# A change to a kernel

A Trainium2 kernel in Tile. Each change is traced through the code before it is run; then its result is given, and at the end why.

## The inputs

From the reference program:

~~~python
D_MODEL = 1024
BATCH = 1
SEQ = 512
DEPTH = 2
MIX_WIDTH = 2 * D_MODEL
HEAD_DIM = 64
BLOCK = 128
SWA_HEADS = (MIX_WIDTH // 4) // HEAD_DIM
SWA_KV_HEADS = SWA_HEADS // 4
SWA_WINDOW = 128
FOX_HEADS = (MIX_WIDTH // 4) // HEAD_DIM
SSM_HEAD_DIM = 64
SSM_HEADS = (MIX_WIDTH // 2) // SSM_HEAD_DIM
SSM_GROUPS = 2
SSM_STATE = 128
SSM_CONV = 4
SSM_CHUNK = 128
MEM_TOKENS = 256
MEM_HEADS = 4
MEM_HEAD_DIM = D_MODEL // MEM_HEADS
ROPE_THETA = 10000.0
EPS = 1e-6
NEG_INF = -1e30
SWA_W = SWA_HEADS * HEAD_DIM
SWA_KV_W = SWA_KV_HEADS * HEAD_DIM
FOX_W = FOX_HEADS * HEAD_DIM
SSM_W = SSM_HEADS * SSM_HEAD_DIM
SSM_BC_W = SSM_GROUPS * SSM_STATE
SSM_CONV_W = SSM_W + 2 * SSM_BC_W
IN_SPLITS = (SWA_W, SWA_KV_W, SWA_KV_W, SWA_W,
             FOX_W, FOX_W, FOX_W, FOX_HEADS, FOX_W,
             SSM_W, SSM_CONV_W, SSM_HEADS)
IN_W = SWA_W + 2 * SWA_KV_W + SWA_W + 4 * FOX_W + FOX_HEADS + SSM_W + SSM_CONV_W + SSM_HEADS
GRID_W = 64
CTX_LEN = 256
NA_HEADS = 6
def setup_inputs(seed=0):
    out = dict(first_inputs(seed))
    for name, value in second_inputs(seed + 1).items():
        if name != "x":
            out[name + "_2"] = value
    return out
def setup_inputs(seed=0):
    import zlib
    import numpy as np
    out = dict(_drawn_inputs(seed))
    spreads = {}
    factors = {'swa_sinks': 8.0,
     'ssm_norm_w': 2.934,
     'norm_xq_w': 8.0,
     'norm_mem_w': 8.0,
     'ctx_2': 2.879,
     'na_q_norm_2': 8.0,
     'na_k_norm_2': 8.0,
     'na_rpb_2': 6.704,
     'hg_norm_2': 2.961}
    for name, (base, spread) in spreads.items():
        noise = np.random.default_rng([zlib.crc32(name.encode()), seed]).standard_normal(out[name].shape)
        drawn = base * np.exp(spread * noise) if base else spread * noise
        out[name] = jnp.asarray(drawn.astype(out[name].dtype))
    for name, factor in factors.items():
        out[name] = (out[name] * factor).astype(out[name].dtype)
    return out
~~~

## The kernel

This version passes the check below. Parts that the changes do not touch are left out, as marked.

~~~python
import math
from contextlib import ExitStack, contextmanager
import numpy as np
import concourse.bass as bass
import concourse.tile as tile
from concourse import mybir
F32 = mybir.dt.float32
F32R = mybir.dt.float32r
BF = mybir.dt.bfloat16
I32 = mybir.dt.int32
U32 = mybir.dt.uint32
U8 = mybir.dt.uint8
AF = mybir.ActivationFunctionType
OP = mybir.AluOpType
AX = mybir.AxisListType
PSUM = bass.MemoryType.PSUM
P = 128
D = 1024
T = 512
KT = D // P
DEPTH = 2
NEG = -1.0e30
BIG = 1.0e37
EPS = 1e-6
O_QA, O_KA, O_VA, O_GA = 0, 512, 640, 768
O_QB, O_KB, O_VB, O_FB, O_GB = 1280, 1792, 2304, 2816, 2824
O_Z, O_XBC, O_DT = 3336, 4360, 5896
PAIR = [h for j in range(4) for h in (j, 4 + j)]
def _pieces(w, nf=1):
    k, n = w.shape
    c = nf * P
    return np.ascontiguousarray(w.reshape(k // P, P, n // c, c).transpose(2, 1, 0, 3).reshape(n // c, P, -1))
def _cols(v):
    return np.ascontiguousarray(v.reshape(-1, P).T)
def _bc(v):
    return np.ascontiguousarray(np.broadcast_to(v.reshape(1, -1), (P, v.size)))
def _heads(base, order, hd=64):
    return np.concatenate([np.arange(base + h * hd, base + (h + 1) * hd) for h in order])
def _const1():
# ... lines 40 to 54 left out
    c["sgn"] = np.tile(np.concatenate([-np.ones(8), np.ones(16)]).astype(f)[None], (P, 1))
# ... lines 56 to 60 left out
    rope = np.concatenate([np.tile(cos, (4, 1)), np.tile(np.concatenate([-sin, sin], 0), (2, 1))], 1)
    return c, b, np.ascontiguousarray(rope)
def _pack(c):
    off, o = {}, 0
    for k, v in c.items():
        off[k] = (o, v.shape[1])
        o += v.shape[1]
    return np.ascontiguousarray(np.concatenate(list(c.values()), 1)), off
def _layout(inp):
    g = {k: np.asarray(v) for k, v in inp.items()}
    A = {}
# ... lines 72 to 85 left out
    vec, vec2, c2 = {}, {}, {}
# ... lines 87 to 120 left out
NACOL = np.arange(64)
NA_WS = np.clip(NACOL - 8, 0, 48)
NA_KS = [0, 8, 24, 32]
LV = (1, 2, 4, 8, 16)
NAORD = np.concatenate([np.arange(16), np.arange(32, 48), np.arange(16, 32), np.arange(48, 64)])
# ... lines 126 to 149 left out
def _rpb(r):
    ci, ri = np.arange(P) // 8, np.arange(P) % 8
    u, rk = np.arange(48), np.arange(8)
    dr = rk[None, None, :] - ri[:, None, None] + 7
    dc = np.clip(u[None, :, None] - 16 - ci[:, None, None] + 15, 0, 30)
    return np.ascontiguousarray(r[:, dr, dc].transpose(1, 0, 2, 3).reshape(P, 6 * 384))
def _layout2(g, A, vec, cst):
# ... lines 157 to 164 left out
    for l in range(DEPTH):
# ... lines 166 to 187 left out
        for nm, key in (("q", "na_q_norm_2"), ("k", "na_k_norm_2")):
            vec[f"w{nm}{l}"] = np.ascontiguousarray(np.tile(g[key][l][NAORD], 2)[:, None])
        vec[f"hgn{l}"] = np.ascontiguousarray(np.tile(g["hg_norm_2"][l], 2)[:, None])
        vec[f"cw2{l}"] = np.ascontiguousarray(
            g["conv_w_2"][l].reshape(3, 2, P).transpose(2, 1, 0).reshape(P, 6))
EW = 11
FILL_NA = (0, 1) * 6
FILL_H = (1, (0, 1, 0, 1, 0, 1, 0), 1, 0)
def feat(x):
    return [x[:, k] for k in range(KT)]
class _K:
    def __init__(self, ctx, tc, A, off, boff):
        self.tc, self.nc, self.A = tc, tc.nc, A
        self.n = self.ns = 0
        self.off, self.boff = off, boff
        self.packs = {}
        self.queue, self.early, self.post = [], [], []
        self.side, self.due = iter(()), 0
        e = ctx.enter_context
        self.pools = {"one": e(tc.tile_pool(name="p_one", bufs=1)),
                      "y": e(tc.tile_pool(name="p_y", bufs=8, reuse_waits="tile"))}
        self.ps = e(tc.tile_pool(name="ps", bufs=1, space=PSUM))
        self.ps_bufs = {"g": 2, "s": 2, "t": 2, "o": 1, "a": 1}
    @contextmanager
    def scope(self, **bufs):
        self.ns += 1
        with ExitStack() as st:
            for nm, n in bufs.items():
                self.pools[nm] = st.enter_context(self.tc.tile_pool(name=f"p{self.ns}_{nm}", bufs=n, reuse_waits="tile"))
            yield
        for nm in bufs:
            del self.pools[nm]
    def nm(self, base="t"):
        self.n += 1
        return f"{base}_{self.n}"
    def tl(self, tag, shape, dt=F32):
        return self.pools[tag].tile(shape, dt, name=self.nm(tag), tag=tag)
    def one(self, name, shape, dt=F32):
        return self.pools["one"].tile(shape, dt, name=name, tag=name)
    def sm(self, name, shape, dt=F32):
        return self.pools["sm"].tile(shape, dt, name=self.nm(name), tag=name)
    def s1(self, name, shape, dt=F32):
        return self.pools["s1"].tile(shape, dt, name=self.nm(name), tag=name)
    def pt(self, tag, shape=None, dt=F32):
        return self.ps.tile(shape or [P, 512], dt, name=self.nm("ps" + tag), tag=tag, bufs=self.ps_bufs[tag])
    def pack(self, pool, *names):
        for n in names:
            t = self.pools[pool].tile([P, self.A[n].shape[1]], F32, name=n + "_sb", tag=n)
            self.nc.sync.dma_start(t, self.A[n])
            self.packs[n] = t
    def c(self, k):
        n, o, w = self.off[k]
        return self.packs[n][:, o:o + w]
    v = c
    def consts(self):
        nc = self.nc
        self.pack("one", "const2")
        self.idf = self.c("id")
        self.onesf = self.one("onesf", [P, P])
        nc.vector.memset(self.onesf, 1.0)
    def consts1(self):
        w = self.A["constb"].shape[1]
        cb = self.s1("cstb", [P, w], BF)
        self.nc.sync.dma_start(cb, self.A["constb"])
        self.pack("s1", "const1")
        self.pack("one", "vec2")
        self.band0b, self.bandb, self.causb, self.idb, selb = (cb[:, o:o + n] for o, n in self.boff.values())
        self.selb = selb[:72]
    def rsqrt(self, ss, n, scale, out=None):
        a = self.s1("rq_a", [P, 36])[:, :n]
        self.nc.vector.tensor_scalar(a, ss, scale, EPS, OP.mult, OP.add)
        return self.newton(a, n, out)
    def newton(self, a, n, out=None):
# ... lines 261 to 266 left out
        for it in range(3):
            t = self.s1("rq_t", [P, 36])[:, :n]
            v.tensor_tensor(t, y, y, OP.mult)
            v.tensor_tensor(t, t, h, OP.mult)
            y2 = out if (it == 2 and out is not None) else self.sm("rq_y", [P, 36])[:, :n]
            v.scalar_tensor_tensor(y2, t, 1.5, y, OP.add, OP.mult)
            y = y2
        return y
    def softplus(self, u, n):
        vec, act = self.nc.vector, self.nc.scalar
        e = self.s1("sp_e", [P, 96])[:, :n]
        vec.scalar_tensor_tensor(e, u, -1.0, u, OP.mult, OP.max)
        act.activation(e, e, AF.Exp, scale=-1.0)
        s = self.s1("sp_s", [P, 96])[:, :n]
        vec.tensor_scalar(s, e, 2.0, None, OP.add)
# ... lines 282 to 289 left out
        vec.scalar_tensor_tensor(t, t, 1.0, s, OP.add, OP.mult)
        vec.tensor_scalar(u, u, 0.0, None, OP.max)
        sp = self.s1("sp_o", [P, 96])[:, :n]
        vec.scalar_tensor_tensor(sp, t, 2.0, u, OP.mult, OP.add)
        return sp
    def enter(self, src, dst, w):
# ... lines 296 to 310 left out
        nc.vector.tensor_tensor(ss[:, :4], ss[:, :4], ss[:, 4:], OP.add)
        rs = self.rsqrt(ss[:, :4], 4, 1.0 / D)
        self.turned(xs, 4, dst, range(4), True)
        rb = self.row_of(rs, 4)
        self.early += [self.load(w[p]) for p in range(2)]
        self.turned(xs, 4, dst, range(4, KT), True)
        return rb
    def to_feat(self, src, nt, dst, tag):
        nc = self.nc
        xs = [[self.tl(tag, [P, 512]) for _ in range(2)] for _ in range(nt)]
        for s in range(2):
            for i in range(nt):
                nc.sync.dma_start(xs[i][s], src[i * P:(i + 1) * P, s * 512:(s + 1) * 512])
        self.turned(xs, nt, dst)
    def turned(self, xs, nt, dst, ks=range(KT), act=False):
        nc = self.nc
        for k in ks:
            ps = self.pt("t")[:, :nt * P]
            for i in range(nt):
                nc.tensor.transpose(ps[:, i * P:(i + 1) * P], xs[i][k // 4][:, (k % 4) * P:(k % 4 + 1) * P], self.idf)
            if k % 2 and not act:
                nc.vector.tensor_copy(dst[:, k], ps)
            else:
                nc.scalar.activation(dst[:, k], ps, AF.Copy)
    def sums(self, x, nt, w=None, tag="ac"):
        acc = None
        wait = None
        def push(k=None):
            nonlocal acc, wait
            if k is None and tag == "ac":
                return acc, wait
            if wait is not None and wait is not acc:
                self.nc.vector.tensor_tensor(acc, acc, wait, OP.add)
            if k is None:
                return (acc,)
            sq = self.tl(tag if acc is None else "t", [P, 512])[:, :nt * P]
            acc = sq if acc is None else acc
            self.nc.scalar.activation(sq, x[k], AF.Square, scale=1.0 if w is None else w[:, k:k + 1])
            wait = sq
        return push
    def all_sums(self, x, nt, tag="ac"):
        push = self.sums(x, nt, None, tag)
        for k in range(KT):
            push(k)
        return push()
    def over_features(self, pq, *sums):
        cols = [[c[:, i:i + P] for c in s] for s in sums for i in range(0, s[0].shape[-1], P)]
        mm = [(n, c[j]) for j in range(2) for n, c in enumerate(cols) if j < len(c)]
        for i, (n, c) in enumerate(mm):
            self.nc.tensor.matmul(pq[:, n:n + 1], c, self.onesf[:, :1], start=i == 0, stop=i == len(mm) - 1)
        return len(cols)
    def fold(self, *sums):
        pq = self.pt("t")
        n = self.over_features(pq, *sums)
        return self.rsqrt(pq[:, :n], n, 1.0 / D)
    def row_of(self, rs, nt, tag="t"):
        pb = self.pt("t")[:, :nt * P]
        for i in range(nt):
            self.nc.tensor.transpose(pb[:, i * P:(i + 1) * P], rs[:, i:i + 1].to_broadcast([P, P]), self.idf)
        rb = self.tl(tag, [P, 512])[:, :nt * P]
        self.nc.scalar.activation(rb, pb, AF.Copy)
        return rb
    def pair(self, tag, w):
        if w <= 256:
            hl = self.tl(tag, [P, 2, 256], F32R)
            return hl[:, 0, :w], hl[:, 1, :w]
        return self.tl(tag, [P, 512], F32R)[:, :w], self.tl(tag, [P, 512], F32R)[:, :w]
    def norm(self, x, nt, wcol, bcol=None, tag="h", keep=None, rb=None, ps=None):
        out = []
        for _ in self.norm_steps(out, x, nt, wcol, bcol, tag, keep, rb, ps):
            pass
        return out
    def norm_steps(self, out, x, nt, wcol, bcol=None, tag="h", keep=None, rb=None, ps=None):
        nc = self.nc
        if rb is None:
            rb = self.row_of(self.fold(self.all_sums(feat(x), nt) if ps is None else ps), nt)
            yield
        for k in range(KT):
            t = self.tl("t", [P, 512])[:, :nt * P]
# ... lines 390 to 400 left out
            out.append((hi, lo))
            yield
    def load(self, src):
        nc = self.nc
        w = src.shape[-1]
        raw = self.tl("wr", [P, 1024])[:, :w]
        nc.sync.dma_start(raw, src)
        hi = self.tl("wh", [P, 1024], F32R)[:, :w]
        nc.scalar.activation(hi, raw, AF.Copy)
        lo = self.tl("wl", [P, 1024], F32R)[:, :w]
        nc.vector.tensor_tensor(lo, raw, hi, OP.subtract)
        return hi, lo
    def ahead(self, src, *tiles):
        self.early += [self.load(src[p]) for p in tiles]
    def mm3(self, ps, a, b, first, last):
        t = self.nc.tensor
        t.matmul(ps, a[0], b[0], start=first, stop=False)
        t.matmul(ps, a[0], b[1], start=False, stop=False)
        t.matmul(ps, a[1], b[0], start=False, stop=last)
    def gemm(self, *args):
        for _ in self.steps(*args):
            pass
    def later(self, *args):
        g = self.steps(*args)
        self.queue.append(g)
        return g
    def fill(self, n=1):
        while n and self.queue:
            if next(self.queue[0], None) is None:
                self.queue.pop(0)
            else:
                n -= 1
    def aside(self):
        self.due += 1
        if self.due % 2 == 0:
            for _ in range(2):
                next(self.side, None)
    def until(self, g):
        while g in self.queue:
            self.fill()
        self.settle()
    def steps(self, src, tiles, sets, cb, nf=1, first=0):
        kk = len(sets[0])
        tiles = list(tiles)
# ... lines 445 to 450 left out
        for group in order:
# ... lines 452 to 455 left out
            for f in range(nf):
                fs = slice(f * P, (f + 1) * P)
                out = [self.pt("g")[:, :sets[s][0][0].shape[-1]] for p, s in group]
                for k in range(kk):
# ... lines 460 to 465 left out
            if group[-1][1] == (0 if first else len(sets) - 1):
                self.aside()
                yield True
    def gate(self, ps, out):
        t = self.tl("tg", [P, 512])[:, :ps.shape[-1]]
        self.nc.scalar.activation(t, ps, AF.Tanh, scale=0.5)
        self.nc.vector.scalar_tensor_tensor(out, t, 1.0, ps, OP.add, OP.mult)
    def hilo(self, src, tag):
        hi, lo = self.pair(tag, src.shape[-1])
        self.nc.scalar.activation(hi, src, AF.Copy)
        self.nc.vector.tensor_tensor(lo, src, hi, OP.subtract)
        return hi, lo
    def stacked(self, src, double):
        act, vec, pool = self.nc.scalar, self.nc.vector, self.nc.gpsimd
        lo_, up_ = slice(0, 64), slice(64, 128)
        if not double:
            o = [self.tl("f2", [P, 512], F32R) for _ in range(2)]
# ... lines 483 to 494 left out
    def scores(self, ps, q, k, last):
        self.nc.tensor.matmul(ps, q, k[0], start=False, stop=False)
        self.nc.tensor.matmul(ps, q, k[1], start=False, stop=last)
    def settle(self):
        while self.post:
            self.post.pop(0)()
    def tokens_later(self, *args):
        self.post.append(lambda: self.tokens(*args))
    def tokens(self, src, nt, dst):
        pp = self.pt("t")[:, :nt * P]
        for i in range(nt):
            self.nc.tensor.transpose(pp[:, i * P:(i + 1) * P], src[:, i * P:(i + 1) * P], self.idf)
        self.nc.scalar.activation(dst, pp.rearrange("p (i d) -> p i d", i=nt), AF.Copy)
    def add_to(self, x, *sums):
        def cb(f, s, ps):
            self.nc.vector.tensor_tensor(x[:, f], x[:, f], ps, OP.add)
            for push in sums:
                push(f)
        return cb
    def small_weights(self, l):
        raw = self.tl("tg", [P, 512])[:, :256]
        self.nc.sync.dma_start(raw, self.A[f"w_s{l}"])
        return raw
    def mixer1(self, l, x, ps, rb):
        nc = self.nc
        A = self.A
        ten, vec, act, pool = nc.tensor, nc.vector, nc.scalar, nc.gpsimd
# ... lines 522 to 526 left out
        V = []
        def cb_v(f, s, ps):
            t = self.tl("tg", [P, 512])
            act.activation(t, ps, AF.Copy)
            o = self.tl("f2", [P, 4, P])
            self.tokens_later(t, 4, o)
            V.append(o)
# ... lines 534 to 538 left out
        def cb_rope(f, s, ps):
            sw = self.tl("tg", [P, 512])
            for b in range(4):
                act.activation(sw[b * 32:(b + 1) * 32], ps[(b ^ 1) * 32:(b ^ 1) * 32 + 32], AF.Copy)
            o = self.tl("t", [P, 512])
            vec.tensor_tensor(o, ps, rope, OP.mult)
            pool.tensor_tensor(sw, sw, rops, OP.mult)
            vec.tensor_tensor(o, o, sw, OP.add)
            qk.append(self.stacked(o, not qk))
        def cb_gate(lst):
            def cb(f, s, ps):
                o = self.tl("f2", [P, 512])
                self.gate(ps, o)
                lst.append(o)
            return cb
# ... lines 554 to 655 left out
        sp, dst, nacs, rows = (got[n] for n in ("sp", "dst", "nacs", "rows"))
        self.side = self.adaln(l)
        kq = []
        def cb_keep(f, s, ps):
            kq.append(self.stacked(ps, f < 18))
# ... lines 661 to 784 left out
        def cb_y(f, s, ps):
            t = self.tl("tg", [P, 512])
            vec.tensor_tensor(t, ps, rb, OP.mult)
            pool.tensor_tensor(x[:, f], x[:, f], t, OP.add)
            push(f)
# ... lines 790 to 794 left out
        nc, A = self.nc, self.A
        vec, act = nc.vector, nc.scalar
# ... lines 797 to 804 left out
        rs = self.rsqrt(ss[:, :2], 2, 1.0 / D)
# ... lines 806 to 810 left out
        ten, vec, act = self.nc.tensor, self.nc.vector, self.nc.scalar
# ... lines 812 to 822 left out
    def memory_kv(self, l, mT, between):
        A = self.A
        act = self.nc.scalar
        kT, vm = [], []
        def cbk(f, s, ps):
            kT.append(self.hilo(ps, "f2"))
        def cbv(f, s, ps):
            if f % 2 == 0:
                vm.append(self.tl("f2", [P, 2, 2, P]))
            t = self.tl("tg", [P, 512])[:, :256]
            act.activation(t, ps, AF.Copy)
            self.tokens_later(t, 2, vm[-1][:, f % 2])
# ... lines 835 to 839 left out
    def memory1(self, l, x, mT, ps, cx):
        nc = self.nc
        A = self.A
        ten, vec, act = nc.tensor, nc.vector, nc.scalar
# ... lines 844 to 846 left out
        def cbq(f, s, ps):
            qT.append(self.hilo(ps, "f2"))
# ... lines 849 to 878 left out
    def final_norm(self, ps):
        nc = self.nc
        pq = self.pt("t")[:, :8]
        self.over_features(pq, *ps)
        rr = self.one("rfin", [P, 2, 4])
        a = self.s1("rq_a", [P, 36])[:, :8]
        m = self.s1("rq_m", [P, 8])
        nc.vector.tensor_scalar(m, pq, 1.0 / D, None, OP.mult)
        nc.vector.tensor_scalar(a[:, :4], m[:, :4], EPS, None, OP.add)
        nc.vector.scalar_tensor_tensor(a[:, 4:], a[:, :4], EPS, m[:, 4:], OP.mult, OP.add)
        self.newton(a, 8, rr.rearrange("p v i -> p (v i)"))
        return rr
    def softmax_rows(self, ss, n, scale):
        vec = self.nc.vector
        w = len(ss)
# ... lines 894 to 908 left out
        ten = self.nc.tensor
# ... lines 910 to 924 left out
        nc, A = self.nc, self.A
# ... lines 926 to 931 left out
        nc.scalar.activation(th, cc, AF.Tanh, scale=0.5)
# ... lines 933 to 968 left out
    def mod_cols(self, l, v, n, w):
        a = self.sm("mA", [P, 8])
        b = self.sm("mB", [P, 8])
        m = self.mod[l]
        self.nc.vector.scalar_tensor_tensor(a, m[:, n + 1, :, v], 1.0, w, OP.add, OP.mult)
        self.nc.vector.tensor_copy(b, m[:, n, :, v])
        return a, b
    def add_gated(self, l, n, x, cx, *sums):
        def cb(f, s, ps):
            dst = (x if s == 0 else cx)[:, f]
            self.nc.vector.scalar_tensor_tensor(dst, ps, self.mod[l][:, n, f, s:s + 1], dst, OP.mult, OP.add)
            if sums:
                sums[s](f)
        return cb
    def mixer2(self, l, x, cx, need, rows, prev):
        nc, A = self.nc, self.A
        ten, vec, act, pool = nc.tensor, nc.vector, nc.scalar, nc.gpsimd
# ... lines 986 to 1005 left out
        V = []
# ... lines 1007 to 1042 left out
            def cb(f, s, ps, f0=f0, raws=raws, pss=pss, ns=len(sets)):
                if s == 0:
                    raws.append(self.tl("e3", [P, 768]))
                n = 4 if s == 0 else 2
                act.activation(raws[-1][:, seg[s]], ps, AF.Copy)
                sq = self.tl("tg", [P, 512])[:, :n * P]
                act.activation(sq, raws[-1][:, seg[s]], AF.Square)
                for i in range(n):
                    c = (f - f0) * 12 + s * 8 + 2 * i
                    ten.matmul(pss[:, c:c + 2], sq[:, i * P:(i + 1) * P], self.c("ind2"),
                               start=f == f0 and s == 0 and i == 0, stop=f == f0 + 2 and s == ns - 1 and i == n - 1)
# ... lines 1054 to 1082 left out
        I, got = [], []
        def cbi(f, s, ps):
            if s == 0:
                I.append(self.tl("v", [P, 9, P]))
            n = 4 if s == 0 else 2
            t = self.tl("tg", [P, 512])[:, :n * P]
            act.activation(t, ps, AF.Copy)
            self.tokens_later(t, n, I[-1][:, 4 * s:4 * s + n])
        def hgrn_in(ft):
            self.hgrn_in(ft, vf, both, mine, got)
            return self.later(vf, [21 + ft], both, cbi)
        ready = [hgrn_in(0)]
        mix = []
        for hp in range(3):
            po = self.pt("o")
            G = self.tl("n", [P, 2, 384])
# ... lines 1099 to 1147 left out
        W = 768 if need else 512
# ... lines 1149 to 1151 left out
        def cbu(f, s, ps):
            if s == 0:
                uu[f - 24] = self.tl("e3", [P, 768])
            act.activation(uu[f - 24][:, seg[s]], ps, AF.Copy)
        def cbc(f, s, ps):
            k = f - 26
            w = ps.shape[-1]
            if s == 0:
                yy[k] = self.tl("e3", [P, 768])
            z = self.tl("xc", [P, 514])
            pool.memset(z[:, 0:w + 2:w + 1], 0.0)
            vec.tensor_tensor(z[:, 1:w + 1], ps, uu[k][:, seg[s]], OP.mult)
            d = yy[k][:, seg[s]]
            vec.tensor_scalar(d, z[:, 0:w], cw[:, k, 0:1], None, OP.mult)
            for j in (1, 2):
                vec.scalar_tensor_tensor(d, z[:, j:j + w], cw[:, k, j:j + 1], d, OP.mult, OP.add)
        def cbb(f, s, ps):
            d = yy[f - 28][:, seg[s]]
            vec.tensor_tensor(d, ps, d, OP.mult)
        def out_part(n, parts, *sums):
            sets = [[self.hilo(o[:, :512], "h") for o in parts]]
            if need:
                sets.append([self.hilo(o[:, 512:], "y") for o in parts])
            self.gemm(A[f"v_o{l}{n}"], range(4), sets, self.add_gated(l, 2, x, cx, *sums), 2)
# ... lines 1176 to 1215 left out
    def hgrn(self, l, ft, got, I, need, om):
        nc = self.nc
        ten, vec, act, pool = nc.tensor, nc.vector, nc.scalar, nc.gpsimd
        W = 768
        SW = 768 if need else 512
        ntl = SW // P
        q, K = got[0], got[1]
        F = self.tl("z2", [P, 2, 768])
        Q = self.tl("z2", [P, 2, 768])
        vec.tensor_scalar(K, K, BIG, None, OP.min)
        act.activation(F, K, AF.Ln, bias=1.0)
        act.activation(F, F, AF.Exp, scale=-1.0)
# ... lines 1228 to 1246 left out
        S = self.tl("n", [P, 768])[:, :64 * ntl].rearrange("p (a i t) -> p a i t", a=2, t=32)
# ... lines 1248 to 1250 left out
        def view(t, off, *dims):
            a = t[:]
            return bass.AP(tensor=a.tensor, offset=a.offset + off, ap=[list(a.ap[0])] + [list(d) for d in dims])
        def level(n, lhs, rhs):
            ps = [self.pt("s")[:, :ntl * n].rearrange("p (i t) -> p i t", t=n) for _ in range(2)]
            for i in range(ntl):
                for a in range(2):
                    for g in range(P // n):
                        t0 = i * P + g * n
                        ten.matmul(ps[a][g * n:(g + 1) * n, i], lhs(a, g, t0), rhs(a, g, t0), start=True, stop=True)
            return ps
        def merge(m):
            k_, q_ = view(K, 0, *dims(m, W)), view(Q, 0, *dims(m, SW))
            vec.tensor_tensor(k_, k_, view(F, m, (2 * m, W // (2 * m)), (768 - m, 2), (0, m)), OP.mult)
            vec.tensor_tensor(q_, q_, view(F, 768 + m, (2 * m, SW // (2 * m)), (-768 - m, 2), (0, m)), OP.mult)
            fd = ((768, 2), (2 * m, W // (2 * m)))
            vec.tensor_tensor(view(F, 0, *fd), view(F, 0, *fd), view(F, m, *fd), OP.mult)
        dims = lambda m, w: ((2 * m, w // (2 * m)), (768 + m, 2), (1, m))
        half = lambda a: slice(a * 64, a * 64 + 64)
        for mi, m in enumerate(LV):
            km = self.tl("f3", [P, 768])
# ... lines 1272 to 1279 left out
        for g in range(4):
            gs = slice(g * 32, g * 32 + 32)
            pool.tensor_copy(Sb[gs, :, :, gs], S[gs])
        for m in (32, 64):
            ps = level(m, lambda a, g, t0: K[half(a), g % 2, t0:t0 + m],
                       lambda a, g, t0: Q[half(a), 1 - g % 2, (o := t0 + (1 - 2 * (g % 2)) * m):o + m])
            for g in range(P // m):
                gs, qs = slice(g * m, g * m + m), slice((g ^ 1) * m, (g ^ 1) * m + m)
                for a in range(2):
                    act.activation(Sb[gs, a, :, qs], ps[a][gs], AF.Copy)
# ... lines 1290 to 1294 left out
        for rev in range(2):
            khn = self.tl("f3", [P, 6, P])
            for i0, i1 in ((0, 4), (4, 6)):
                pp = self.pt("t")
                for i in range(i0, i1):
                    ten.transpose(pp[:, (i - i0) * P:(i - i0 + 1) * P], K[:, rev, i * P:(i + 1) * P], self.idf)
                act.activation(khn[:, i0:i1].rearrange("p i c -> p (i c)"), pp[:, :(i1 - i0) * P], AF.Copy)
            pd = self.pt("s")
            for i in range(6):
                for a in range(2):
                    ten.matmul(pd[half(a), i * 64:(i + 1) * 64], khn[:, i, half(a)], I[:, i, half(a)], start=True, stop=True)
            order = (5, 4, 3, 2, 1, 0) if rev else (4, 5, 0, 1, 2, 3)
            for n, c in enumerate(order[:-1]):
# ... lines 1308 to 1336 left out
        vec.tensor_copy(ssh[:, :2 * ntl], pv[:, :2 * ntl])
        rs = self.rsqrt(ssh[:, :2 * ntl], 2 * ntl, 1.0 / 64)
        rx = sq.rearrange("p (i c) -> p i c", c=P)
        vec.tensor_copy(sq[:, :SW].rearrange("p (i d) -> p i d", d=64),
                        rs[:, :, None].to_broadcast([P, 2 * ntl, 64]))
        gate = got[3]
        for i0, i1 in ((0, 4), (4, 6)):
# ... lines 1344 to 1347 left out
            for i in range(i0, i1):
                ten.transpose(pb[:, (i - i0) * P:(i - i0 + 1) * P], rx[:, i], self.idf)
            o2 = osum[:, i0 * P:i1 * P]
            vec.scalar_tensor_tensor(o2, gate[:, i0 * P:i1 * P], 0.5, o2, OP.mult, OP.mult)
            vec.scalar_tensor_tensor(o2, o2, self.v(f"hgn{l}"), pb[:, :w], OP.mult, OP.mult)
        om.append(osum)
    def router(self, l, v, x, nt, tag):
        ten, vec = self.nc.tensor, self.nc.vector
# ... lines 1356 to 1359 left out
        pb = self.pt("t")[:, :16]
        for k in range(KT):
            ten.matmul(pb, b2[:, k:k + 1].to_broadcast([P, P]), wr[:, k, :16], start=k == 0, stop=k == KT - 1)
        vec.tensor_copy(y[:, 256:272], pb)
        vec.tensor_tensor(wr, wr, a2[:, :, None].to_broadcast([P, 8, 32]), OP.mult)
        squares = self.sums(feat(x), nt, None, "y")
        pl = self.pt(tag)[:, :nt * P]
        wait = []
        def push(k=None):
            if k is not None:
                squares(k)
                wait.append(k)
            if k is None or len(wait) == 6:
                for j in wait[:4]:
                    ten.matmul(pl[32 * (j % 4):32 * (j % 4) + 32], wr[:, j], x[:, j], start=j < 4, stop=j >= 4)
                del wait[:4]
            return None if k is not None else (squares(), pl, y)
        return push
    def route(self, l, v, x, nt, cap, state, got):
        nc = self.nc
        ten, vec, act = nc.tensor, nc.vector, nc.scalar
        W = nt * P
        sums, pl, wr = state
        lb = wr[:, 256:272]
        rs = self.fold(sums)
        lt = self.tl("t", [P, 512])[:, :W]
        act.activation(lt, pl, AF.Copy)
        yield
        pp = self.pt("t")[:, :W]
        for i in range(nt):
            ten.transpose(pp[:, i * P:(i + 1) * P], lt[:, i * P:(i + 1) * P], self.idf)
        lg = self.s1(f"lg{v}", [P, 4, 16])[:, :nt]
        vec.tensor_reduce(lg, pp.rearrange("p (i g e) -> p i e g", i=nt, g=4)[:, :, :16], AX.X, OP.add)
        vec.tensor_tensor(lg, lg, rs[:, :, None].to_broadcast([P, nt, 16]), OP.mult)
        vec.tensor_tensor(lg, lg, lb[:, None, :].to_broadcast([P, nt, 16]), OP.add)
        yield
        m = self.sm(f"rm{v}", [P, 4])[:, :nt]
        vec.tensor_reduce(m, lg, AX.X, OP.max)
        wide = self.s1(f"aff{v}", [P, 4, 32])[:, :nt]
        vec.memset(wide, 0.0)
        aff = wide[:, :, :16]
        vec.tensor_tensor(aff, lg, m[:, :, None].to_broadcast([P, nt, 16]), OP.subtract)
        act.activation(aff, aff, AF.Exp)
        vec.tensor_reduce(m, aff, AX.X, OP.add)
        vec.reciprocal(m, m)
        vec.tensor_tensor(aff, aff, m[:, :, None].to_broadcast([P, nt, 16]), OP.mult)
        for i in range(nt):
            g = 32 * (2 if v else i // 2)
            ten.matmul(self.pa[g:g + 32, (i % 2) * P:(i % 2 + 1) * P], wide[:, i], self.idf, start=True, stop=True)
        yield
        for i in range(nt):
            raw, row = self.tl("in", [P, D]), self.tl("row", [P, D])
            for s in range(2):
                pq = self.pt("s")
                for k in range(4):
                    ten.transpose(pq[:, k * P:(k + 1) * P], x[:, 4 * s + k, i * P:(i + 1) * P], self.idf)
                act.activation(row[:, s * 512:(s + 1) * 512], pq, AF.Copy, scale=rs[:, i:i + 1])
                act.activation(raw[:, s * 512:(s + 1) * 512], pq, AF.Copy)
            nc.gpsimd.dma_start(self.normed[v][i * P:(i + 1) * P, :], row)
            nc.gpsimd.dma_start(self.acc[v][i * P:(i + 1) * P, :], raw)
        gate = self.s1(f"gate{v}", [P, D])
        for s in range(2):
            pq = self.pt("t")
            for k in range(4):
                ten.transpose(pq[:, k * P:(k + 1) * P],
                              self.mod[l][:, 5, 4 * s + k, v:v + 1].to_broadcast([P, P]), self.idf)
            act.activation(gate[:, s * 512:(s + 1) * 512], pq, AF.Copy)
        if v == 0:
            self.misc = self.tl("y", [P, 512])
            nc.scalar.dma_start(self.misc[:, 256:384], self.A["flip"])
            val = self.misc[:96, 192:256]
            idx = self.s1("idx", [96, 64], U32)
            wk = self.tl("y", [96, 512])[:, :256]
            self.top = self.misc[:96, 128:192], val
            for n in range(8):
                r = slice(0, 96 if n < 4 and self.two else 64)
                c = slice(8 * n, 8 * n + 8)
                left = (wk if n else self.pa)[r]
                vec.max(val[r, c], left)
                vec.max_index(idx[r, c], val[r, c], left)
                if n < 7:
                    vec.match_replace(wk[r], val[r, c], left, -1.0)
        yield
        fi, val = self.top
        if v == 0:
            vec.tensor_copy(fi[:64], idx[:64])
            vec.tensor_scalar(fi[32:64], fi[32:64], 256.0, None, OP.add)
            if self.two:
                vec.tensor_copy(fi[64:, :32], idx[64:, :32])
        ne = P // cap
        ng = 16 // ne
        pgs = [self.pt("t")] + ([] if v else [self.pt("o")])
        pg = pgs[0]
        for h in range(1 if v else 2):
            p0 = 64 if v else 32 * h
            f_, v_ = (a[p0:p0 + 16, :cap] for a in (fi, val))
            one = self.idf[p0:p0 + 16]
            for r in range(ne):
                o = pgs[h][r * cap:(r + 1) * cap]
                ten.matmul(o[:, :ng], f_, one[:, p0 + r:p0 + 16:ne], start=True, stop=False)
                ten.matmul(o[:, 8:16], v_, one[:, p0 + r % 2:p0 + 16:2], start=False, stop=r > 0)
                if r == 0:
                    ten.matmul(o[:, 16:32], f_, one[:, p0:p0 + 16], start=False, stop=bool(v))
                    if v == 0:
                        ten.matmul(o[:, 32:48], v_, one[:, p0:p0 + 16], start=False, stop=True)
        gi = self.s1(f"gi{v}", [P, ng], U32)
        si = self.s1(f"si{v}", [cap, 16], U32)
        vw = self.s1(f"vw{v}", [P, 8])
        if v:
# ... lines 1469 to 1471 left out
        else:
            both, first, flip = self.misc[:, :112], self.misc[:, 112:128], self.misc[:, 256:384]
            vec.tensor_copy(both[:, :16], pg[:, :16])
            vec.tensor_copy(both[:, 64:80], pgs[1][:, :16])
            vec.tensor_copy(both[:64, 16:48], pg[:64, 16:48])
            vec.tensor_copy(both[:64, 80:112], pgs[1][:64, 16:48])
            pq = self.pt("t")
            ten.matmul(pq[:, :16], flip, both[:, 64:80], start=True, stop=True)
            ten.matmul(pq[:64, 16:48], flip[:64, :64], both[:64, 80:112], start=True, stop=True)
            for n, i0, v0, w, out in ((P, 0, 8, 8, gi), (64, 16, 32, 16, si)):
                a, b = (t[:n, i0:i0 + w] for t in (both, pq))
                va, vb = (t[:n, v0:v0 + w] for t in (both, pq))
                f = first[:n, :w]
                vec.tensor_tensor(f, va, vb, OP.is_ge)
                if n == P:
                    vec.tensor_tensor(vw, va, vb, OP.max)
                vec.tensor_tensor(a, a, b, OP.subtract)
                vec.tensor_tensor(a, a, f, OP.mult)
                vec.tensor_tensor(out, a, b, OP.add)
        got[v] = gi, si, vw, gate
    def ffn(self, l, x, cx, need, states):
        nc, A = self.nc, self.A
        ten, vec, act = nc.tensor, nc.vector, nc.scalar
# ... lines 1495 to 1497 left out
            ee = (2 * q, 2 * q + 1)
            if what == "gu":
                pieces += [A[f"{n}{l}"][2 * e + j] for j in range(2) for n in ("eg", "eu") for e in ee]
            else:
                pieces += [A[f"ed{l}"][2 * e + j] for j in range(2) for e in ee]
        spare = [x[:, :4], x[:, 4:], cx.rearrange("p (k h) c -> p k (h c)", h=2)]
        loaded = []
        def fetch():
            n = len(loaded) % (EW + len(spare))
            raw = self.tl("ew", [P, 4, 512]) if n < EW else spare[n - EW]
            nc.sync.dma_start(raw, pieces[len(loaded)].rearrange("p (k c) -> p k c", k=4))
            loaded.append(raw)
        nxt = [0]
        def eload():
            if nxt[0] == len(loaded):
                fetch()
            nxt[0] += 1
            return loaded[nxt[0] - 1]
        for _ in range(EW):
            fetch()
        streams = [(0, x, 4, 64)] + ([(1, cx, 2, 32)] if need else [])
        self.two = need
        got = {}
        run = [self.route(l, v, xs, nt, cap, states[v], got) for v, xs, nt, cap in streams]
        self.pa = self.pt("a")[:, :256]
        for i in range(6):
            for r in run if i > 2 or 1 else run:
                next(r, None)
        self.experts(l, acts, got, eload)
        if need:
            self.reload(x, cx)
    def gather(self, v, gi, n):
        row = self.tl("in", [P, D])
        self.nc.gpsimd.indirect_dma_start(row[:], None, self.normed[v][:, :],
                                          bass.IndirectOffsetOnAxis(ap=gi[:, n:n + 1], axis=0))
        return row
    def modulated(self, v, row):
        nc = self.nc
        o = self.tl("xg", [P, KT, P])
        a2, b2 = self.mods[v]
        for s in range(2):
            pq = self.pt("t")
            for k in range(4):
                nc.tensor.transpose(pq[:, k * P:(k + 1) * P], row[:, (4 * s + k) * P:(4 * s + k + 1) * P], self.idf)
            for k in range(4):
                d = 4 * s + k
                nc.scalar.activation(o[:, d], pq[:, k * P:(k + 1) * P], AF.Identity, scale=a2[:, d:d + 1], bias=b2[:, d:d + 1])
        return o
    def experts(self, l, acts, got, eload):
        nc = self.nc
        ten, vec, act, pool = nc.tensor, nc.vector, nc.scalar, nc.gpsimd
        self.mods = {v: self.mod_cols(l, v, 3, self.v(f"n2{l}")) for v in got}
        two = 1 in got
        rows, xg, hid = {}, {}, {}
        def fetch(q):
            for v in range(1 + (two and q % 2 == 0)):
                if q < 8:
                    rows[v, q] = self.gather(v, got[v][0], q // 2 if v else q)
        def inputs(q):
            for v in range(1 + (two and q % 2 == 0)):
                if q < 8:
                    xg[v, q] = xg[v, q + v] = self.modulated(v, rows.pop((v, q)))
        def hidden(q, v, g, u, n):
            th = self.tl("t", [P, 512])[:n]
            act.activation(th, g, AF.Tanh, scale=0.5)
            vec.scalar_tensor_tensor(th, th, 1.0, g, OP.add, OP.mult)
            if v:
# ... lines 1565 to 1569 left out
            for f in range(4):
                ten.transpose(pp[:, f, :n], th[:, f * P:(f + 1) * P], self.idf[:n, :n])
            h = self.tl(f"hid{v}", [P, 4, n])
            act.activation(h, pp[:, :, :n], AF.Copy)
            hid[v, q] = h
        def gate_up(q):
            pg, pu = self.pt("g"), self.pt("g")
            pv = self.pt("o") if two else None
            x0 = xg[0, q]
            for j in range(2):
                w = [[eload() for _ in range(2)] for _ in range(2)]
                if two:
                    for k in range(4):
                        d = 4 * j + k
# ... lines 1584 to 1598 left out
        def down(q):
            w = [[eload() for _ in range(2)] for _ in range(2)]
            if two:
                gi, si, val, gate = got[1]
                ps = self.pt("a")
                for f in range(4):
                    for j in range(2):
                        for e in range(2):
                            r = (2 * j + e) * 32
                            ten.matmul(ps[r:r + 32], hid[1, q][:, f, e * 32:(e + 1) * 32], w[j][e][:, f],
                                       start=f == 0, stop=f == 3)
                y = self.tl("row", [P, D])
                for j in range(2):
                    r = slice(j * 64, j * 64 + 64)
                    c = slice(j * 512, (j + 1) * 512)
                    vec.scalar_tensor_tensor(y[:64, c], ps[r], val[r, q:q + 1], gate[r, c], OP.mult, OP.mult)
                self.scatter(1, y, si, q, 32)
            gi, si, val, gate = got[0]
            y = self.tl("row", [P, D])
            for j in range(2):
                ps = self.pt("s")
                for f in range(4):
                    for e in range(2):
                        ten.matmul(ps[e * 64:(e + 1) * 64], hid[0, q][:, f, e * 64:(e + 1) * 64], w[j][e][:, f],
                                   start=f == 0, stop=f == 3)
                c = slice(j * 512, (j + 1) * 512)
                vec.scalar_tensor_tensor(y[:, c], ps, val[:, q:q + 1], gate[:, c], OP.mult, OP.mult)
            self.scatter(0, y, si, q, 64)
        fetch(0)
# ... lines 1628 to 1636 left out
    def scatter(self, v, y, si, q, n):
        for e in range(2):
            self.nc.gpsimd.indirect_dma_start(
                self.acc[v][:, :], bass.IndirectOffsetOnAxis(ap=si[:, 2 * q + e:2 * q + e + 1], axis=0),
                y[e * n:(e + 1) * n, :], None, compute_op=OP.add)
    def reload(self, x, cx):
        nc = self.nc
        ss = self.s1("ssr", [P, 6])
        for v, xs, nt, c0 in ((1, cx, 2, 0), (0, x, 4, 2)):
            for i in range(nt):
                row = self.tl("in", [P, D])
                nc.scalar.dma_start(row, self.acc[v][i * P:(i + 1) * P, :])
                j = self.tl("row", [P, D])
# ... lines 1650 to 1658 left out
    def block2(self, x, cx, rb, dram, out):
        self.rs2 = self.one("rs2", [P, 6])
        for l in range(DEPTH):
            need = l < DEPTH - 1
            with self.scope(v=3, z2=4, n=1, e3=5, sb=1, f3=9, h=16, t=5, tg=2, xc=1, wr=2, wh=2, wl=2, sm=2, s1=1):
                states = self.mixer2(l, x, cx, need, *rb)
            self.normed = [dram.tile([n, D], F32, name=f"normed{l}{n}", tag=f"n{n}") for n in ((T, 256) if need else (T,))]
            self.acc = [dram.tile([n, D], F32, name=f"acc{l}{n}", tag=f"a{n}") for n in (T, 256)] if need else [out]
            with self.scope(ew=EW, row=4, **{"in": 4}, xg=4, hid0=2, **({"hid1": 2} if need else {}), t=5, sm=2, s1=1):
                self.ffn(l, x, cx, need, states)
            rb = None, self.rs2
def tile_body(ctx, tc, A, off, boff, out):
    nc = tc.nc
    K = _K(ctx, tc, A, off, boff)
    dram = ctx.enter_context(tc.tile_pool(name="p_dram", bufs=1, space=bass.MemoryType.DRAM))
# ... lines 1674 to 1690 left out
def kernel(**inputs):
# ... lines 1692 to 1696 left out
    for name, a in layout.items():
        a = np.ascontiguousarray(a)
        arrays[f"in_{name}_dram"] = a
        aps[name] = nc.dram_tensor(f"in_{name}_dram", a.shape, mybir.dt.from_np(a.dtype), kind="ExternalInput").ap()
    out = nc.dram_tensor("out_0_dram", (T, D), F32, kind="ExternalOutput").ap()
# ... lines 1702 to 1707 left out
~~~

## The check

Each version is built for the chip and then run in the instruction-level simulator with its race detector on. The run must end, and the outputs must be finite and agree with the reference within bounds. A version can fail by a data race, a semaphore race, a deadlock, NaN or inf, wrong values, a read of memory that it has not written, or a refusal by the build. The simulator fills memory that was never written with NaN and refuses most reads of bytes that still belong to an earlier tile. Tile gives a tile its slot at its first write; tiles of one tag take their slots in the order in which the code first writes them, while other ready work may be reordered; a deadlock over slots is found when the kernel is built.

## Change 1, to the kernel above

~~~diff
--- before.py
+++ after.py
@@ -1403,20 +1403,43 @@
         vec.tensor_reduce(m, aff, AX.X, OP.add)
         vec.reciprocal(m, m)
         vec.tensor_tensor(aff, aff, m[:, :, None].to_broadcast([P, nt, 16]), OP.mult)
+        if v == 0:
+            self.wk = self.tl("y", [96, 512])[:, :256]
+        pa = self.pt("s")[:, :256]
         for i in range(nt):
             g = 32 * (2 if v else i // 2)
-            ten.matmul(self.pa[g:g + 32, (i % 2) * P:(i % 2 + 1) * P], wide[:, i], self.idf, start=True, stop=True)
+            ten.matmul(pa[g:g + 32, (i % 2) * P:(i % 2 + 1) * P], wide[:, i], self.idf, start=True, stop=True)
+        r = slice(64, 96) if v else slice(0, 64)
+        vec.tensor_copy(self.wk[r], pa[r])
         yield
-        for i in range(nt):
-            raw, row = self.tl("in", [P, D]), self.tl("row", [P, D])
+        def rows(i, tag, out, scale):
+            row = self.tl(tag, [P, D])
             for s in range(2):
                 pq = self.pt("s")
                 for k in range(4):
                     ten.transpose(pq[:, k * P:(k + 1) * P], x[:, 4 * s + k, i * P:(i + 1) * P], self.idf)
-                act.activation(row[:, s * 512:(s + 1) * 512], pq, AF.Copy, scale=rs[:, i:i + 1])
-                act.activation(raw[:, s * 512:(s + 1) * 512], pq, AF.Copy)
-            nc.gpsimd.dma_start(self.normed[v][i * P:(i + 1) * P, :], row)
-            nc.gpsimd.dma_start(self.acc[v][i * P:(i + 1) * P, :], raw)
+                act.activation(row[:, s * 512:(s + 1) * 512], pq, AF.Copy, scale=scale)
+            nc.gpsimd.dma_start(out[i * P:(i + 1) * P, :], row)
+        if v == 0:
+            self.misc = self.tl("y", [P, 512])
+            nc.scalar.dma_start(self.misc[:, 256:384], self.A["flip"])
+            val = self.misc[:96, 192:256]
+            idx = self.s1("idx", [96, 64], U32)
+            wk = self.wk
+            self.top = self.misc[:96, 128:192], val
+            for n in range(8):
+                r = slice(0, 96 if n < 4 and self.two else 64)
+                c = slice(8 * n, 8 * n + 8)
+                left = wk[r]
+                vec.max(val[r, c], left)
+                vec.max_index(idx[r, c], val[r, c], left)
+                if n < 7:
+                    vec.match_replace(wk[r], val[r, c], left, -1.0)
+        for i in range(nt):
+            rows(i, "row", self.normed[v], rs[:, i:i + 1])
+        yield
+        for i in range(nt):
+            rows(i, "in", self.acc[v], 1.0)
         gate = self.s1(f"gate{v}", [P, D])
         for s in range(2):
             pq = self.pt("t")
@@ -1424,21 +1447,6 @@
                 ten.transpose(pq[:, k * P:(k + 1) * P],
                               self.mod[l][:, 5, 4 * s + k, v:v + 1].to_broadcast([P, P]), self.idf)
             act.activation(gate[:, s * 512:(s + 1) * 512], pq, AF.Copy)
-        if v == 0:
-            self.misc = self.tl("y", [P, 512])
-            nc.scalar.dma_start(self.misc[:, 256:384], self.A["flip"])
-            val = self.misc[:96, 192:256]
-            idx = self.s1("idx", [96, 64], U32)
-            wk = self.tl("y", [96, 512])[:, :256]
-            self.top = self.misc[:96, 128:192], val
-            for n in range(8):
-                r = slice(0, 96 if n < 4 and self.two else 64)
-                c = slice(8 * n, 8 * n + 8)
-                left = (wk if n else self.pa)[r]
-                vec.max(val[r, c], left)
-                vec.max_index(idx[r, c], val[r, c], left)
-                if n < 7:
-                    vec.match_replace(wk[r], val[r, c], left, -1.0)
         yield
         fi, val = self.top
         if v == 0:
@@ -1519,9 +1527,8 @@
         self.two = need
         got = {}
         run = [self.route(l, v, xs, nt, cap, states[v], got) for v, xs, nt, cap in streams]
-        self.pa = self.pt("a")[:, :256]
         for i in range(6):
-            for r in run if i > 2 or 1 else run:
+            for r in run:
                 next(r, None)
         self.experts(l, acts, got, eload)
         if need:
~~~

### Trace

1. Hunks in order.
 - `route`, stage 3: `self.wk` is now a pool "y" tile `[96, 512]`, columns 0:256, made when `v == 0`. A local `pa` comes from PSUM tag "s" instead of `self.pa` from tag "a". A VectorE copy moves `pa[r]` to `self.wk[r]`, with r = 0:64 or 64:96.
 - `route`, stage 4: helper `rows` replaces the joint raw/row loop. The top-k block moves ahead of the row work and reads `wk` in SBUF on every trip. The `normed` rows (tag "row") follow, then a new `yield`, then the `acc` rows (tag "in") and `gate`.
 - The old top-k block after `gate` goes.
 - `ffn`: `self.pa` goes, and the loop condition becomes plain `run`.

2. Do six `next` calls still finish each generator? The yields now stand after `lt`, after `lg`, after the `wk` copy, after the `normed` rows and after `gate`, which makes five. The sixth `next` runs from `fi, val = self.top` to `got[v] = gi, si, vw, gate`. `for i in range(6)` gives exactly six, so `got` is complete before `self.experts`. The old code used five and left one spare; the spare is now spent.

3. Does `self.wk` exist, and is it filled, before each use? Each trip runs v=0 and then v=1.
 - Trip i=2: v=0 makes `self.wk` and copies rows 0:64; v=1 copies rows 64:96.
 - Trip i=3: v=0 runs the top-k, reading rows 0:96 for n=0..3 and 0:64 for n=4..7.
 Both copies are therefore traced before the first `vec.max`, and Tile orders these reads after those writes. In the last layer `self.two` is False, there is no v=1, and `r` is 0:64 for all eight trips, so unwritten rows 64:96 are never read. Columns 256:512 are outside the view.

4. Are all bytes of `pa[r]` written before the copy?
 - For v=0, nt=4: i=0 gives g=0, columns 0:128; i=1 gives g=0, columns 128:256; i=2 and i=3 give g=32 with the same two column ranges. Rows 0:64 by 256 columns are full.
 - For v=1, nt=2: g=64 with both column halves fills rows 64:96.
 Each matmul's stationary `wide[:, i]` has 32 columns, of which 16 were zeroed by `vec.memset(wide, 0.0)`, so each writes 32 rows. The two values of v now have separate "s" tiles, and each reads only its own quadrants.

5. Can `start=True` matmuls in one bank spoil each other? By the Trainium skill's PSUM page, `first_mm` clears status bits over the bank and the written quadrants, and leaves the data. Each of these matmuls is a whole group with `stop=True`, and nothing later accumulates on them. The second half's clear therefore leaves the first half's numbers standing.

6. Is the new copy legal? VectorE reads one PSUM input and writes SBUF in fp32, with start partitions 0 or 64 on both sides, and 64 or 32 partitions. PSUM for a 512-wide fp32 tile is one bank. Tag "s" keeps two slots, so total banks stay 2+2+2+1+1 = 8.

7. Can the slots of "s" jam? Trip 2 takes one for v=0, released by its copy, and one for v=1, released by its copy. Trip 3's `pq` tiles take slots in code order, each released after one ScalarE `activation`. The copy itself waits only for the matmuls and a "y" slot. If `router` was called with an "s" or "a" tag (that call is left out), its `pl` is last read by `act.activation(lt, pl, AF.Copy)` in trip 0, before trip 2.

8. Can the "y" ring jam? Old first writes ran `misc`, then `wk`; now `wk`, then `misc`. The number of "y" tiles in `route` is still two. The visible older holders whose last readers stand in `route` are each router's weight tile and its sum tile, four for two streams. The sums are last read by `self.fold(sums)` in trip 0, and `lb = wr[:, 256:272]` in trip 1. Both precede trip 2 for both streams, so the earlier first write of `wk` waits on nothing later in code. With eight slots, these 4 + 2 fit even if none of them were released. Users in left-out lines cannot be counted, but no printed "y" release falls between trips 2 and 3 on which the move would depend.

9. Does the top-k still compute the same? For n=0: `max` of `wk`, `max_index` of the same `left`, then `match_replace` in place. The former first trip read PSUM and wrote `wk`; the copy gives identical fp32 contents. Trips n=1..6 are as before; n=7 skips the replacement. In-place replacement is equal-address, and it comes after `max_index` in code, so Tile's WAR edge orders it. Operands `val[r, c]` and `wk[r]` both start at partition 0, so no different-quadrant pair arises.

10. Are `misc` and `self.top` ready? `misc` gets the flip DMA in columns 256:384; `val` is 192:256 and `fi` 128:192, all disjoint. For rows 64:96, only `val` columns 0:32 are written (n<4), and the later consumer takes `[:cap]` with cap 32. In trip 5, v=0 fills `fi[64:, :32]` before v=1 takes `fi[64:80, :32]`. The order holds.

11. The row helper: `rows(i, "row", self.normed[v], rs[:, i:i + 1])` writes both 512 halves of `row` from four transposes each, then DMAs all 1024 columns. `rows(i, "in", self.acc[v], 1.0)` repeats this with immediate scale 1.0, giving the raw values. Transposing twice changes cost only. For four slots of "row", v=0 uses four and v=1 two more, which wait for the first two DMAs. Those DMAs depend only on their own activations, so they finish; "in" behaves alike in trip 4.

12. Is x still intact for the later `acc` rows? `spare` reuses x and `cx` as expert weights, but `for _ in range(EW)` loads 11 pieces, all into "ew" tiles (n < EW). A spare is reached only by later `eload` calls in `experts`, after all six trips. Tile's WAR edges hold the DMA until the trip 4 transposes have read x.

13. Is the delayed `acc` write ordered before its accumulating scatter? The DMA page of the Trainium skill says two DMAs on one queue are not ordered and that an accumulate needs a semaphore wait. The base write is traced in trip 4 and `scatter` in `experts`, on the same DRAM object `self.acc[v]`, so Tile records the overlap and emits the wait. The move changes neither their order nor that dependence. `normed` writes in trip 3 likewise precede `gather`. In the last layer `self.acc` is `[out]`, still written before it is scattered to.

14. Do removed names leave a reader? `self.pa` was read by the matmul and by `left`; both now use `pa` or `wk`. The "a" use in `down` makes its own tile. Left-out lines of `route` sit in the `if v:` branch for index output; a read of `self.pa` there cannot be checked, though its role there is `gi`/`si`.

15. Weighing: no fault was found. The riskiest new access is the top-k's read of `wk[0:96]` across two generators. It is closed by the loop that runs v=1's trip 2, with `vec.tensor_copy(self.wk[r], pa[r])`, before v=0's trip 3. The next is the count of yields, closed by `range(6)`. The forecast is a pass.

Verdict before the run: it passes the check (chance of passing: 93 in 100).

### Result

The version deadlocked.

~~~text
DeadlockException: Deadlock detected!
Tile ew_3932_19422 (needed by I-19423, InstDMACopy from kernel.py::1516) is waiting for a slot of tag 'ew' of pool 'p3_ew' (bufs=11); all of that tag's slots are held by ew_3796_18773, ew_3797_18775, ew_3798_18777, ew_3799_18779, ew_3800_18781, ew_3801_18783, ew_3802_18785, ew_3803_18787, ew_3804_18789, ew_3805_18791, ew_3806_18793.
Tile rq_y_3825_18840 (needed by I-18841, InstTensorScalarPtr from kernel.py::272) is waiting for a slot of tag 'rq_y' of pool 'p3_sm' (bufs=2); all of that tag's slots are held by rq_y_3816_18819, rq_y_3823_18835.
If the tiles on a line above must be live at the same time, raise bufs= for their tag or give some of them another tag.
  line 1709, in kernel: with tile.TileContext(nc) as tc:
~~~

## Trying a fix

The `rq_y` line is the root: both slots are held by `rq_y_3816_18819`, likely stream 0's `rs`, and `rq_y_3823_18835`, which stream 1's `newton` still reads while it needs `rq_y_3825_18840`. Stream 0's `rs` is last read by its `normed` rows. Formerly these rows could run ahead of stream 1's `newton`. Now `pa = self.pt("s")[:, :256]` puts stream 1's `pa` before those rows' `pq` in the first-write order of "s". That `pa` needs stream 1's `lg`, hence its `newton`, which needs the slot that the rows would free: a cycle. The `ew` line is its consequence, since the experts never release weights. A repair must take `pa` out of the row tiles' order. Tag "a" does so without new storage; a saved copy of `rs` would need SBUF.

~~~diff
--- before.py
+++ after.py
@@ -1406,5 +1406,5 @@
         if v == 0:
             self.wk = self.tl("y", [96, 512])[:, :256]
-        pa = self.pt("s")[:, :256]
+        pa = self.pt("a")[:, :256]
         for i in range(nt):
             g = 32 * (2 if v else i // 2)
~~~

Stream 0's row tiles again come first among `route`'s "s" tiles, so they can finish, free `rs` and let stream 1's `newton` proceed. Tag "a" has one slot, so stream 1's `pa` waits for stream 0's copy into `wk`, which needs nothing from stream 1's `pa`; `down` takes "a" only later. Bank and SBUF totals stay. The remaining risk is an unseen "y" or "a" holder, or a second fault behind the deadlock; a pass is likely. Chance of passing: 88 in 100.

The patched version passed the check.

The run confirms that moving `pa` off "s" breaks the cycle; it was not run on a chip. The patch cures the fault. The wait of stream 1's `pa` for stream 0's copy is its price, as "a" has one slot. The copy in `wk`, the early top-k and the split rows stay. `rsqrt`'s `out` offers another place to mend: a slot for `rs` outside "rq_y". So the sentence before the run that a repair "must take `pa` out of the row tiles' order" is too strict; that is one way to break the cycle. The printed loop of `newton` ends with an "rq_y" tile and returns it when no `out` is given, so stream 0's `rs` holds such a slot until its `normed` rows have read it; only its match with the name `rq_y_3816_18819` is read from the order of the names.

## Why change 1 failed

The check's stated rule decides: tiles of one tag are first written in code order, while other ready work may be reordered. In the passing kernel `self.pa` came from tag "a", and no "s" tile of stream 1 stood before stream 0's rows in `route`. Those rows could therefore run early and free the "rq_y" slot, although the code writes them after stream 1's `fold`.

On a chip. The build stops while the instructions are being ordered, so no program exists and nothing reaches a chip.

The trace in hindsight. Step 7 went wrong: "Trip 2 takes one for v=0, released by its copy, and one for v=1, released by its copy", closed with "The copy itself waits only for the matmuls and a "y" slot." It assumed that v=1's matmuls could always run, and never followed `wide` back through `lg` to `rs`. It counted slots in "s" without asking what each tile's first write needs from other tags.

No step looked at `rq_y`. The printed loop in `newton` takes `self.sm("rq_y", [P, 36])` on each trip, except the third when `out` is given; `fold` gives none, and the scope around `ffn` sets `sm=2`. One `rs` held for v=0 plus `y` and `y2` for v=1 makes three tiles for two slots.

Step 11's claim that the row DMAs "depend only on their own activations, so they finish" fails too: those activations need `pq` slots queued behind v=1's `pa`. Its ""in" behaves alike in trip 4" fails for the same reason, and step 15's forecast of a pass rests on steps 7 and 11.

To carry over. When a change moves a tile onto a shared tag, as here between interleaved generators, trace what the first write of each earlier tile in that tag depends on, through other tags, and check whether any of those slots is freed only by work that needs a later tile of the same tag. Count results returned from a helper's rotating tag as holders until their last reader.
